# A change to a kernel

A Trainium2 kernel in raw Bass. Each change is traced through the code before it is run; then its result is given, and at the end why.

## The inputs

From the reference program:

~~~python
D_MODEL = 1024
BATCH = 1
SEQ = 1024
DEPTH = 2
CTX_LEN = 256
GRID_W = 64
D_BRANCH = D_MODEL // 2
N_EVEN = (DEPTH + 1) // 2
N_ODD = DEPTH // 2
POOL_WINDOWS = (2, 4, 8, 16)
POOL_GROUP = D_BRANCH // len(POOL_WINDOWS)
SHORT_CONV_W = 3
RWKV_HEAD = 64
RWKV_HEADS = D_BRANCH // RWKV_HEAD
D_DECAY_LORA = 32
D_AAA_LORA = 32
D_GATE_LORA = 96
CONF_CONV_W = 31
EVEN_IN = 6 * D_BRANCH
ODD_IN = 8 * D_BRANCH
NORM_EPS = 1e-6
LNX_EPS = 64e-5
CONF_LN_EPS = 1e-5
_first_inputs = first_inputs
_narrow_inputs = first_inputs
DEPTH_2 = 1
N_ATT_HEADS = 8
ATT_HEAD_DIM = 64
ATT_WIDTH = N_ATT_HEADS * ATT_HEAD_DIM
KV_LATENT = 128
IDX_HEADS = 4
IDX_DIM = 64
TOPK_MAX = 256
Q_BLOCK = 128
N_MLP_GROUPS = 8
MLP_GROUP_DIM = 64
MLP_WIDTH = N_MLP_GROUPS * MLP_GROUP_DIM
CHUNK = 128
MIX_WIDTH = ATT_WIDTH + MLP_WIDTH
D_FF = 2816
DEEPNORM_ALPHA = float((2 * DEPTH_2) ** 0.25)
DEEPNORM_BETA = float((8 * DEPTH_2) ** -0.25)
LN_EPS = 1e-5
_first_inputs_2 = second_inputs
def setup_inputs(seed=0):
    out = dict(first_inputs(seed))
    for name, value in second_inputs(seed + 1).items():
        if name != "x":
            out[name + "_2"] = value
    return out
def setup_inputs(seed=0):
    import zlib
    import numpy as np
    out = dict(_drawn_inputs(seed))
    spreads = {}
    factors = {'kv_norm_g_2': 2.745}
    for name, (base, spread) in spreads.items():
        noise = np.random.default_rng([zlib.crc32(name.encode()), seed]).standard_normal(out[name].shape)
        drawn = base * np.exp(spread * noise) if base else spread * noise
        out[name] = __import__('jax').numpy.asarray(drawn.astype(out[name].dtype))
    for name, factor in factors.items():
        out[name] = (out[name] * factor).astype(out[name].dtype)
    return out
~~~

## The kernel

This version passes the check below. Parts that the changes do not touch are left out, as marked.

~~~python
from contextlib import ExitStack, contextmanager
import itertools
import concourse.bass as bass
import numpy as np
from concourse import mybir
P = 128
D = 1024
KD = D // P
SEQ = 1024
CTX = 256
T = SEQ + CTX
DB = 512
JB = DB // P
# ... lines 14 to 26 left out
N_LEVELS = 6
HALF = 64
# ... lines 29 to 43 left out
class Link:
    def __init__(self, eng, sem):
        self.eng, self.sem, self.loop, self.here = eng, sem, 0, 0
    def __call__(self, ins):
        self.here += 1
        ins.then_inc(self.sem.h, 1)
# ... lines 50 to 63 left out
def program(nc, A):
# ... lines 65 to 80 left out
    with root:
        def sb(ctx, name, shape):
            return ctx.enter_context(nc.sbuf_tensor(name, shape, fp32))
        def sem(name):
            return Sem(nc, root, name)
        def two_views(ctx, name, shape, dtypes=(fp32, fp32r)):
# ... lines 87 to 89 left out
        PS = root.enter_context(nc.psum_tensor("PS", [P, 8 * 512], fp32))
        def bank(b, n=512, at=0):
            return PS[:, b * 512 + at:b * 512 + at + n]
# ... lines 93 to 185 left out
        class Parts:
            def __init__(self, ctx, name, kt, width):
                self.high = ctx.enter_context(nc.sbuf_tensor(f"{name}_high", [P, kt, width], fp32r))
                self.low = ctx.enter_context(nc.sbuf_tensor(f"{name}_low", [P, kt, width], fp32r))
# ... lines 190 to 193 left out
        class Weights:
            def __init__(self, ctx, name, kt):
                self.raw, self.raw_rest = two_views(ctx, f"{name}_raw", [P, 2, kt, P])
                self.high = ctx.enter_context(nc.sbuf_tensor(f"{name}_wh", [P, 2, kt, P], fp32r))
# ... lines 198 to 284 left out
        class Norm(Cut):
# ... lines 286 to 402 left out
            def on_act(self, act):
                for c, (t, w) in enumerate(self.chunks):
# ... lines 405 to 407 left out
                    for k in range(KD):
                        act.wait_ge(scaled.h, self.at(scaled) + self.count(c, k))
                        high = self.parts.high[:, k, t:t + w]
                        if self.bias is None:
                            ins = high_part(high, self.t(c, k))
                        else:
                            ins = nc.scalar.activation(high, self.t(c, k), ACT.Identity, bias=self.bias(k, c))
                        ins.then_inc(high_ready.h, 1)
# ... lines 416 to 418 left out
            def low(self, dve, c, k):
# ... lines 420 to 422 left out
                if self.bias is None:
                    ins = low_part(low, self.t(c, k), high)
                else:
                    ins = nc.vector.scalar_tensor_tensor(low, self.t(c, k), self.bias(k, c), high.bitcast(fp32),
                                                         ALU.add, ALU.subtract)
                ins.then_inc(parts_ready.h, 1)
# ... lines 429 to 482 left out
        def combine_stage(name, ring, w_dram, rhs, chunks, groups, update, squares, norm, primed, following, cut=Cut):
# ... lines 484 to 572 left out
        def in_e_stage(ring, parts, head, following):
# ... lines 574 to 589 left out
            def flat(t):
                return t[:, 0:SEQ].rearrange("p (l w) -> p l w", w=LINE), t[:, SEQ:T]
# ... lines 592 to 598 left out
            with ExitStack() as ctx:
# ... lines 600 to 611 left out
                with nc.Block("in_e") as block:
# ... lines 613 to 709 left out
                    def _(dve):
# ... lines 711 to 720 left out
                        def finish(m):
# ... lines 722 to 726 left out
                            if q == U:
                                if i == 0:
                                    dve.wait_ge(pool_step.h, pool_step.base + 1)
                                main, tail = zip(lines(pad, 8, LW), flat(psum(m)))
# ... lines 731 to 752 left out
                            elif q == GC:
# ... lines 754 to 756 left out
                                main, tail = zip(lines(cpad, 1, QL), flat(psum(m)), flat(yb))
# ... lines 758 to 760 left out
                                for tap in range(3):
                                    w = v("sconv_w", 4 * tap + i)
                                    for o, x in zip(flat(yb), lines(cpad, tap, QL)):
# ... lines 764 to 774 left out
                        def matvec(r):
                            dve.wait_ge(rest_in[r % 2].h, rest_in[r % 2].base + 16 * (r // 2 + 1))
                            for w in range(1 if r >= 24 else 2):
                                ins = nc.vector.tensor_tensor_reduce(
                                    out=junk, in0=slots[:, r % 2], in1=cs[:, w], scale=1.0, scalar=0.0, op0=ALU.mult,
                                    op1=ALU.add, accum_out=rest[:, r, w:w + 1])
                                if w == 0 and r < 24:
                                    link(ins)
                            ins.then_inc(rest_done.h, 1)
# ... lines 784 to 1111 left out
                            spread(j)
                        bonus_sums(JB - 1)
            loaded.base += 32
            for q in u_in:
                q.base += 16
            for q in gz_in:
                q.base += 32
            for q in gz_stored + bon_stored:
                q.base += 16 * (JB // 2)
            for q in (bon_part, bon_made, bon_summed, bon_ready):
                q.base += JB
        def scan_stage():
            NC = P // HALF
            MASKED = 6
            PRODUCTS = 16
            LOADS = 16 * 8
            PIECE_AT = (2, 6, 10, 12)
            CTX_TURNS, MAIN_TURNS = CTX // P, SEQ // P
            LAST = CTX_TURNS + MAIN_TURNS - 1
            LEVELS = N_LEVELS - 1
            T_DONE = 2 * 2 + 2 * 4 * (LEVELS - 1)
            X_DONE = 2 * 2 + 2 * 4 * (LEVELS - 2)
            XT_DONE = 2 * 4 * LEVELS
            M_STRICT, M_INCL, M_PAIR_T, M_EYE, M_QUAD, M_LEVELS = range(6)
            T_V, T_A, T_B, T_K = range(4)
            halves = [slice(0, HALF), slice(HALF, P)]
            with ExitStack() as ctx:
                tin = sb(ctx, "scan_tin", [P, 12, JB, P])
                AR = sb(ctx, "AR", [P, 2, 2, JB, NC, 2, HALF])
                Bc = sb(ctx, "Bc", [P, JB, NC, 2, HALF])
                Kc = sb(ctx, "Kc", [P, JB, NC, 2, HALF])
                Vc = sb(ctx, "Vc", [P, JB, NC, 2, HALF])
                cum = sb(ctx, "cum", [P, 2, JB, P])
                cex = sb(ctx, "cex", [P, 2, JB, P])
                E1 = sb(ctx, "E1", [P, 2, JB, P])
                tok = sb(ctx, "tok", [P, 2, 4, NC, JB, P])
                plog = sb(ctx, "plog", [P, 2, 2, 2, JB, NC])
                fold = sb(ctx, "fold", [P, 2, NC, 2, JB])
                LMB = sb(ctx, "LMB", [P, NC, 2 * JB, P])
                LMK = sb(ctx, "LMK", [P, NC, 2 * JB, P])
                X0 = sb(ctx, "X0", [P, NC, 2 * JB, HALF])
                XT0 = sb(ctx, "XT0", [P, NC, 2 * JB, HALF])
                X = sb(ctx, "X", [P, NC, 2 * JB, HALF])
# ... lines 1155 to 1170 stand in the diff
                reset_in = slot_in[1]
                ld_in, akk_in, rkv_in = landed[0:2], landed[2], landed[3]
                kab = v("k_a", 0, 4).unsqueeze(2).to_broadcast([P, JB, P])
                units = [(j, h, d) for j in range(JB) for h in range(2) for d in range(2)]
                def own_half(c, d):
                    return c if d == 0 else 1 - c
                def tokens(c, d):
                    return halves[own_half(c, d)]
                def two_banks(b, w=512):
                    return PS[:, b * 512:(b + 2) * 512].rearrange("p (b n) -> p b n", b=2)[:, :, 0:w]
                def unit_at(j, h):
                    return h * JB + j
                def all_turns(body):
                    for g in range(LAST + 1):
                        body(g, g % 2, None if g < CTX_TURNS else g - CTX_TURNS)
                with nc.Block("scan") as block:
                    @block.sync
                    def _(sp):
                        sp.dma_start(reset[:, :, :], A["reset"]).then_inc(reset_in.h, 16)
                        flat_in = scan_in[:].rearrange("a j p t -> p (a j) t")
                        to = tin[:, :].rearrange("p f j t -> p (f j) t")
                        PIECES = ((2, 1, 2, 0), (8, 1, 2, 1), (0, 2, 0, 0), (3, 1, 3, 0), (4, 2, 4, 0), (6, 2, 0, 1),
                                  (9, 1, 3, 1), (10, 2, 6, 1))
                        def load_turn(fwd, bwd, transposed=None, products=None):
                            for n, (lo, count, at, d) in enumerate(PIECES):
                                if n and transposed and n < 4:
                                    sp.wait_ge(S["transposed"], transposed + 2 * n)
                                elif n and products is not None:
                                    sp.wait_ge(S["products"], products + PIECE_AT[n - 4])
                                t = (fwd, bwd)[d]
                                sp.dma_start(to[:, lo * JB:(lo + count) * JB, :],
                                             flat_in[:, at * JB:(at + count) * JB, t:t + P]).then_inc(scan_in_sem.h, 16)
                        def load_first(lo, at, n, t, q):
                            sp.dma_start(to[:, lo * JB:(lo + n) * JB, :], flat_in[:, at * JB:(at + n) * JB, t:t + P])\
                                .then_inc(q.h, 16)
                        fwd, bwd = CTX_AT, CTX_AT + P
                        load_first(4, S_LD0, 1, fwd, ld_in[0])
                        load_first(10, S_LD1, 1, bwd, ld_in[1])
                        sp.dma_start(masks[:, :, :], A["masks"]).then_inc(loaded.h, 16)
                        load_first(5, S_A0, 1, fwd, akk_in)
                        load_first(3, S_KK, 1, fwd, akk_in)
                        load_first(11, S_A1, 1, bwd, akk_in)
                        load_first(9, S_KK, 1, bwd, akk_in)
# ... lines 1214 to 1222 left out
                    def _(dve):
                        link = Link(dve, dve_step)
                        r, k_, vv, kk, ld, aa = range(6)
                        def prepare(g, p):
# ... lines 1227 to 1275 left out
                            for d in range(2):
                                dve.wait_ge(S["exp_ready"], g * 2 + (d + 1))
                                for c in ((slice(0, NC),), (1, 0))[d]:
# ... lines 1279 to 1285 left out
                                    nc.vector.scalar_tensor_tensor(AR[:, p, 0, :, c, d], f(tin[:, 6 * d + kk]), -1.0,
                                                                   f(E1[:, d]), ALU.mult, ALU.mult)
                                    last = nc.vector.tensor_tensor(AR[:, p, 1, :, c, d], f(tin[:, 6 * d + r]),
# ... lines 1289 to 1293 left out
                        def body(g, p, out):
# ... lines 1295 to 1297 left out
                                for _ in range(n):
                                    next(steps, None)
                            def decayed(dst, c, b):
                                strict_incl = masks[:, M_STRICT:M_INCL + 1].rearrange("p q t -> p (q t)")
                                return nc.vector.copy_predicated(
                                    dst[:, c], strict_incl.unsqueeze(1).to_broadcast([P, 2 * JB, P]).bitcast(mybir.dt.int32),
                                    PS[:, b * 512:(b + 2) * 512].rearrange("p (u t) -> p u t", t=P))
                            def pairs_turned(c, b):
                                src = PS[:, b * 512:(b + 2) * 512].rearrange("p (u t) -> p u t", t=HALF)
                                return nc.vector.copy_predicated(
                                    XT0[:, c], masks[:, M_PAIR_T].unsqueeze(1).to_broadcast([P, 2 * JB, HALF])
                                    .bitcast(mybir.dt.int32), src[:, 0::2])
                            def pairs(c):
                                return nc.vector.transpose(X0[:, c].rearrange("p u t -> p (u t)"),
                                                           XT0[:, c].rearrange("p u t -> p (u t)"))
                            for c in range(NC):
                                dve.wait_ge(S["products"], g * PRODUCTS + 4 * (c + 1))
                                decayed(LMB, c, 4 * c)
                                pairs_turned(c, 4 * c).then_inc(S["masked"], 1)
                                dve.wait_ge(S["masked"], g * MASKED + 2 * c + 1)
                                pairs(c).then_inc(S["masked"], 1)
                            for lv in range(1, LEVELS + 1):
                                for c in range(NC):
                                    dve.wait_ge(S["t_done"], g * T_DONE + (2 + 2 * c if lv == 1 else
                                                                           4 + 8 * (lv - 2) + 4 * c + 4))
                                    if lv == 1:
                                        m = masks[:, M_QUAD].unsqueeze(1).to_broadcast([P, 2 * JB, HALF])
                                        ins = nc.vector.tensor_tensor(
                                            TT[:, c], bank(2 + 2 * c).rearrange("p (u t) -> p u t", t=HALF), m,
                                            ALU.mult)
                                    else:
                                        at = M_LEVELS + 2 * (lv - 2)
                                        m = masks[:, at:at + 2].unsqueeze(2).to_broadcast([P, 2, JB, HALF])
                                        by_head = lambda x: x.rearrange("p h (j t) -> p h j t", j=JB)
                                        ins = nc.vector.tensor_tensor(
                                            TT[:, c].rearrange("p (h j) t -> p h j t", h=2),
                                            by_head(two_banks(2 + 2 * c, 256)), m, ALU.mult)
                                    ins.then_inc(S["t_ready"], 1)
                                    if lv == 1:
                                        dve.wait_ge(S["products"], g * PRODUCTS + 4 * (NC + c + 1))
                                        decayed(LMK, c, 0).then_inc(S["masked"], 1)
                                    else:
                                        fill(2)
# ... lines 1341 to 1352 stand in the diff
                                st = ST[:, :, :, :]
                                link(nc.vector.tensor_tensor(st.rearrange("p d j v -> p d (j v)"),
                                                             st.rearrange("p d j v -> p d (j v)"), two_banks(2, 256),
                                                             ALU.add))
                                factor = fold[:, p, 1] if c == 0 else fold[:, 1 - p, 0]
                                nc.vector.tensor_tensor(st, st, factor.unsqueeze(3).to_broadcast([P, 2, JB, HALF]),
                                                        ALU.mult).then_inc(S["st_ready"], 1)
                        all_turns(body)
                        link.end()
                    @block.scalar
                    def _(act):
                        link = Link(act, act_step)
                        def exponentials(g, p, d):
                            act.wait_ge(S["cum_ready"], g * 2 + (d + 1))
                            link(nc.scalar.activation(E1[:, d], cex[:, d], ACT.Exp, scale=-EXP_HALF))
                            yield
                            link(nc.scalar.activation(cex[:, d], cum[:, d], ACT.Exp, scale=-EXP_HALF))
                            yield
                            nc.scalar.activation(cum[:, d], cum[:, d], ACT.Exp, scale=EXP_HALF)
                            yield
                            nc.scalar.activation(fold[:, p, :, d], fold[:, p, :, d], ACT.Exp, scale=-EXP_HALF)\
                                .then_inc(S["exp_ready"], 1)
                        def copy_turned(g, p, lo, hi):
                            for n in range(lo, hi):
                                act.wait_ge(S["transposed"], g * 8 + (n + 1))
                                nc.scalar.activation(tok[:, p, n // 2, n % 2].rearrange("p j k -> p (j k)"), bank(6 + n % 2),
                                                     ACT.Copy).then_inc(S["tok_ready"], 1)
                        def identities():
                            act.wait_ge(loaded.h, loaded.base + 16)
                            act.wait_ge(pool_step.h, pool_step.base + 2)
                            eye = masks[:, M_EYE].unsqueeze(1).to_broadcast([P, NC * 2 * JB, HALF])
                            for x in (LMB[:, :, :, 0:HALF].rearrange("p c u t -> p (c u) t"),
                                      X0[:, :].rearrange("p c u t -> p (c u) t"),
                                      XT0[:, :].rearrange("p c u t -> p (c u) t")):
                                nc.scalar.activation(x, eye, ACT.Copy)
                        act.wait_ge(stored[1].h, stored[1].base)
                        for d in range(2):
                            for _ in exponentials(0, 0, d):
                                pass
                            if d == 0:
                                identities()
                        copy_turned(0, 0, 0, 8)
                        def body(g, p, out):
                            last = g == LAST
                            exps = [iter(()) if last else exponentials(g + 1, 1 - p, d) for d in range(2)]
                            def move(dst, src, done, n, ready):
                                act.wait_ge(S[done], n)
                                nc.scalar.activation(dst, src, ACT.Copy).then_inc(S[ready], 1)
                            flat = lambda x, c: x[:, c].rearrange("p u t -> p (u t)")
                            def keep_turned(lo, hi):
                                if not last:
                                    copy_turned(g + 1, 1 - p, lo, hi)
                            for lv in range(1, LEVELS + 1):
                                for c in range(NC):
                                    by_head = lambda x: x[:, c].rearrange("p (h j) t -> p h (j t)", h=2)
                                    xt_n = g * XT_DONE + (8 * (lv - 1) + 4 * c + 4)
                                    if lv == 1:
                                        move(flat(X, c), bank(2 + 2 * c), "x_done", g * X_DONE + (2 + 2 * c), "x_ready")
                                        act.wait_ge(S["xt_done"], xt_n)
                                        nc.scalar.activation(by_head(XT)[:, 0], bank(6 + c, 256), ACT.Copy)
                                        nc.scalar.activation(by_head(XT)[:, 1], bank(3 + 2 * c, 256), ACT.Copy)\
                                            .then_inc(S["xt_ready"], 1)
                                    elif lv < LEVELS:
                                        move(by_head(X), two_banks(2 + 2 * c, 256), "x_done",
                                             g * X_DONE + (4 + 8 * (lv - 2) + 4 * c + 4), "x_ready")
                                        move(flat(XT, c), bank(6 + c), "xt_done", xt_n, "xt_ready")
                                    else:
                                        move(by_head(XT), two_banks(2 + 2 * c, 256), "xt_done", xt_n, "xt_ready")
                                    if lv == 2:
                                        move(flat(AKV, c), bank(c), "akv_done", g * (2 * NC) + (2 * c + 2), "akv_ready")
                                    if lv in (3, 4):
                                        for _ in range(2):
                                            next(exps[lv - 3], None)
# ... lines 1426 to 1435 stand in the diff
                                keep_turned(4 * c, 4 * c + 2)
                                if out is not None:
                                    act.wait_ge(S["o_done"], out * (4 * NC) + (4 * c + 4))
                                    for d in range(2):
                                        nc.scalar.activation(osb[:, d, :, tokens(c, d)],
                                                             bank(4 + d, 256, c * 256).rearrange("p (j t) -> p j t", j=JB),
                                                             ACT.Copy).then_inc(o_ready.h, 1)
                                keep_turned(4 * c + 2, 4 * c + 4)
                            if out is None:
                                return
                            act.wait_ge(o_ready.h, o_ready.base + out * 4 + 4)
                            for d in range(2):
                                t = out * P if d == 0 else out * -P + (SEQ - P)
                                act.dma_start(scan_out[d][:, :, t:t + P], osb[:, d]).then_inc(scan_stored.h, 16)
                        all_turns(body)
                        link.end()
                        act.wait_ge(scan_stored.h, scan_stored.base + 32 * MAIN_TURNS)
                    @block.gpsimd
                    def _(pool):
                        def join_values(g):
                            if g:
                                pool.wait_ge(scan_in_sem.h, g * LOADS + scan_in_sem.base)
                            else:
                                pool.wait_ge(rkv_in.h, rkv_in.base + 32)
                            for d in range(2):
                                for c in range(NC):
                                    nc.gpsimd.tensor_copy(Vc[:, :, c, d], tin[:, 6 * d + 2, :, tokens(c, d)])\
                                        .then_inc(S["v_ready"], 1)
                        for n, x in enumerate((plog[:, :, :, :, :, :], LMB[:, :, :, :], LMK[:, :, :, :], ST[:, :, :, :])):
                            nc.gpsimd.memset(x, 0.0).then_inc(pool_step.h, 1)
                        join_values(0)
                        def body(g, p, out):
                            if g != LAST:
                                join_values(g + 1)
                        all_turns(body)
                    @block.tensor
                    def _(pe):
                        def turn_over(g, p, lo, hi):
                            if lo == 0:
                                for d in range(2):
                                    pe.wait_ge(S["prepared"], g * 2 + (d + 1))
                                pe.wait_ge(S["v_ready"], g * 4 + 4)
                            for n in range(lo, hi):
# ... lines 1479 to 1481 left out
                                for j in range(JB):
                                    src = (Vc[:, j], AR[:, p, 0, j], Bc[:, j], Kc[:, j])[m][:, c]
                                    ins = nc.tensor.transpose(bank(6 + n % 2, P, j * P), src.rearrange("p d t -> p (d t)"),
                                                              ident[:, :])
                                ins.then_inc(S["transposed"], 1)
                        turn_over(0, 0, 0, 8)
                        def body(g, p, out):
                            last_turn = g == LAST
                            first_turn = g == 0
                            def decayed_products(c, src, b, done):
                                for j, h, d in units:
                                    hp, dp = halves[h], halves[d]
                                    ins = nc.tensor.matmul(bank(b + h, P, j * P)[dp], src[hp, j, c, d],
                                                           AR[hp, p, :, j, c, d], start=True, stop=True)
                                    if j == JB - 1:
                                        ins.then_inc(S[done], 1)
                            def within(b, lhsT, rhs_, done):
                                for j, h, d in units:
                                    u, dp = unit_at(j, h), halves[d]
                                    ins = nc.tensor.matmul(bank(b, HALF, u * HALF)[dp], lhsT[dp, u], rhs_(dp, u, j, h),
                                                           start=True, stop=True)
                                    if j == JB - 1 and h == 1:
                                        ins.then_inc(S[done], 1)
                            def spread(place, src, lhsT, rhs_, done):
                                for j, h, d in units:
                                    u, at = unit_at(j, h), halves[src(h, d)]
                                    b, n, to = place(h, d)
                                    ins = nc.tensor.matmul(bank(b, HALF, (n + j) * HALF)[halves[to]], lhsT[at, u],
                                                           rhs_[at, u], start=True, stop=True)
                                    if j == JB - 1:
                                        ins.then_inc(S[done], 1)
                            same = lambda h, d: d
                            crossed = lambda h, d: d ^ h
                            def t_products(lv, c):
                                if lv == 1:
                                    pe.wait_ge(S["masked"], g * MASKED + 2 * (c + 1))
                                    within(2 + 2 * c, LMB[:, c, :, 0:HALF], lambda dp, u, j, h: X0[dp, c, u], "t_done")
                                    return
                                if lv == 2:
                                    pe.wait_ge(S["xt_ready"], g * (2 * LEVELS) + (c + 1))
                                pe.wait_ge(S["x_ready"], g * (2 * (LEVELS - 1)) + (2 * (lv - 2) + c + 1))
                                spread(lambda h, d: (2 + 2 * c + h, 0, d ^ h), same, LMB[:, c, :, 0:HALF], X[:, c], "t_done")
                            def x_products(lv, c):
# ... lines 1525 to 1527 left out
                                        pe.wait_ge(S["tok_ready"], g * 8 + 8)
                                else:
                                    pe.wait_ge(S["xt_ready"], g * (2 * LEVELS) + (2 * (lv - 2) + c + 1))
                                pe.wait_ge(S["t_ready"], g * (2 * LEVELS) + (2 * (lv - 1) + c + 1))
                                if lv == 1:
                                    within(2 + 2 * c, XT0[:, c], lambda dp, u, j, h: TT[dp, c, u], "x_done")
                                    spread(lambda h, d: ((6 + c, 3 + 2 * c)[h], 0, d ^ h), same, TT[:, c], XT0[:, c],
                                           "xt_done")
                                elif lv < LEVELS:
                                    spread(lambda h, d: (2 + 2 * c + h, 0, d), crossed, XT[:, c], TT[:, c], "x_done")
                                    spread(lambda h, d: (6 + c, h * JB, d ^ h), crossed, TT[:, c], XT[:, c], "xt_done")
                                else:
                                    spread(lambda h, d: (2 + 2 * c + h, 0, d), crossed, TT[:, c], XT[:, c], "xt_done")
                            decayed_products(0, Bc, 0, "products")
                            if out is not None:
                                pe.wait_ge(o_ready.h, o_ready.base + out * 4)
                            decayed_products(1, Bc, 4, "products")
                            pe.wait_ge(S["masked"], g * MASKED + 1)
                            decayed_products(0, Kc, 0, "products")
                            if not first_turn:
                                pe.wait_ge(S["st_ready"], g * NC)
                            t_products(1, 0)
                            t_products(1, 1)
                            x_products(1, 0)
                            pe.wait_ge(S["masked"], g * MASKED + 5)
                            decayed_products(1, Kc, 0, "products")
                            x_products(1, 1)
                            for lv in range(2, LEVELS + 1):
                                for c in range(NC):
                                    t_products(lv, c)
                                if lv == 2:
                                    for c in range(NC):
                                        if c == 0:
                                            pe.wait_ge(S["masked"], g * MASKED + 6)
                                        within(c, LMK[:, c, :, 0:HALF],
                                               lambda dp, u, j, h: tok[dp, p, T_V, c, j, halves[h]], "akv_done")
                                for c in range(NC):
                                    x_products(lv, c)
                            def across(b, lhsT, rhs_, done, inc, start=True, stop=True, begin=False, at=0):
                                for j, h, d in units:
                                    hp = halves[h]
                                    ins = nc.tensor.matmul(bank(b + d, HALF, at + j * HALF)[hp], lhsT(j, h, d), rhs_(j, h, d),
                                                           start=start if not begin else j == 0, stop=stop,
                                                           skip_group_check=True)
# ... lines 1572 to 1601 stand in the diff
                                                               AR[hp, p, 1, j, c, d], start=j == 0,
# ... lines 1603 to 1608 stand in the diff
                                    across(2, lambda j, h, d: tok[halves[d], p, T_K, c, j, halves[h]],
                                           lambda j, h, d: tok[halves[d], p, T_V, c, j, halves[h]], None, False,
                                           stop=False, begin=True)
                                pe.wait_ge(S["sa_ready"], g * NC + (c + 1))
                                if not end:
                                    across(2, lambda j, h, d: tok[halves[d], p, T_B, c, j, halves[h]],
                                           lambda j, h, d: SA[halves[d], c, unit_at(j, h)], "u_done", True, start=False)
                                if out is not None:
                                    pe.wait_ge(S["r_done"], out * (2 * NC) + (2 * c + 2))
                                    across(o_bank, lambda j, h, d: tok[halves[d], p, T_V, c, j, halves[h]],
                                           lambda j, h, d: LMK[halves[d], c, unit_at(j, h), HALF:P], None, False,
                                           start=False, stop=False, at=c * 256)
                                    across(o_bank, lambda j, h, d: SA[halves[d], c, unit_at(j, h)],
                                           lambda j, h, d: LMB[halves[d], c, unit_at(j, h), HALF:P], "o_done", True,
                                           start=False, at=c * 256)
                                if not last_turn:
                                    turn_over(g + 1, 1 - p, 4 * c + 2, 4 * c + 4)
                        all_turns(body)
            loaded.base += 16
            reset_in.base += 16
            for q in ld_in:
                q.base += 16
            akk_in.base += 64
            rkv_in.base += 32
            slot_in[0].base += LOADS * LAST
            pool_step.base += 4
            stored[0].base += 32 * MAIN_TURNS
            o_ready.base += 4 * MAIN_TURNS
        def rwkv_out_stage(yT, ring, following):
            OF, OB, BON, GZ = range(4)
            NH = 2 * JB
            turns = [(c, j) for c in range(2) for j in range(JB)]
            row_in, side_in = landed, slot_in
            rows_added, rows_centred, rows_kept, heads_summed = norm_done, mean_done, sq_done, sum_done
            heads_spread, rows_scaled = cen_done, y_ready
            with ExitStack() as ctx:
                tin = sb(ctx, "ro_tin", [P, JB, 4, SEQ])
                o = sb(ctx, "ro_o", [P, JB, SEQ])
                sq = sb(ctx, "ro_sq", [P, 2, SEQ])
                rstd = sb(ctx, "ro_rstd", [NH, SEQ])
                centre = sb(ctx, "ro_centre", [P, P])
                head_ones = sb(ctx, "ro_head_ones", [P, P])
                heads_in = sb(ctx, "ro_heads_in", [P, JB, NH])
# ... lines 1652 to 1994 left out
        def ffn_stage(name, ring, w_up, w_down, head, norm, is_last, following):
            KH = KD // 2
# ... lines 1997 to 2040 left out
            with ExitStack() as ctx:
# ... lines 2042 to 2053 left out
                halves = [(s, k) for s in range(2) for k in (0, KH)]
                slots = [more[:, n] for n in range(3)] + [ring.raw[:, s, k:k + KH] for s, k in halves]
                slots += [ring.low_raw[:, s, k:k + KH] for s, k in halves]
                rests = [more_rest[:, n] for n in range(3)] + [ring.raw_rest[:, s, k:k + KH] for s, k in halves]
                rests += [ring.low[:, s, k:k + KH] for s, k in halves]
                highs = [ring.high[:, s, k:k + KH] for s, k in halves]
# ... lines 2060 to 2102 left out
                def down_at(u):
                    if u >= KF - 2:
                        n = 2 * (u - (KF - 2))
                        flat = lambda x: x.rearrange("p i (m t) -> p (i m) t", t=P)
                        return flat(xr[:, T2, n:n + 2]), flat(xh[:, T2, n:n + 2]), flat(xl[:, T2, n:n + 2])
# ... lines 2108 to 2112 left out
                with nc.Block(name) as block:
# ... lines 2114 to 2260 left out
                    def _(act):
                        def x_part(o, i, n):
                            high, bias = row(xh, o, i), row_bias(o, i)
                            if bias is None:
                                ins = high_part(high, row_source(o, i))
                            else:
                                ins = nc.scalar.activation(high, row_source(o, i), ACT.Identity, bias=bias)
                            ins.then_inc(x_high.h, 1)
# ... lines 2269 to 2379 left out
                    def _(dve):
                        def x_rest(o, i, n):
                            dve.wait_ge(x_high.h, x_high.base + n + 1)
                            high, low, bias = row(xh, o, i), row(xl, o, i), row_bias(o, i)
                            if bias is None:
                                ins = low_part(low, row_source(o, i), high)
                            else:
                                ins = nc.vector.scalar_tensor_tensor(low, row_source(o, i), bias, high.bitcast(fp32), ALU.add,
                                                                     ALU.subtract)
                            ins.then_inc(x_low.h, 1)
# ... lines 2390 to 2562 left out
        def mixer_stage(mT, ring, head, following):
# ... lines 2564 to 2590 left out
            with ExitStack() as mixer:
# ... lines 2592 to 2641 left out
                with ExitStack() as ctx:
# ... lines 2643 to 2665 left out
                    with nc.Block("in_2") as block:
# ... lines 2667 to 2688 left out
                        def _(pe):
# ... lines 2690 to 2701 left out
                            def unit(u):
# ... lines 2703 to 2707 left out
                                hp = slice(h % 2 * 64, h % 2 * 64 + 64)
                                nc.tensor.matmul(bank(UNIT_BANKS[u % 4], w), mT[hp, h // 2, b * P:b * P + P],
                                                 mT[hp, 2 + h % 2, t:t + w], start=True, stop=True)\
# ... lines 2711 to 2841 left out
                        def _(dve):
# ... lines 2843 to 2845 left out
                            def add_unit(u):
# ... lines 2847 to 2849 left out
                                if h == 0:
                                    ins = nc.vector.tensor_scalar(out, rl[:, u % 4, 0:w], wis[:, b, 0:1], None, ALU.mult)
                                else:
                                    ins = nc.vector.scalar_tensor_tensor(out, rl[:, u % 4, 0:w], wis[:, b, h:h + 1], out,
                                                                         ALU.mult, ALU.add)
                                ins.then_inc(S["unit_summed"], 1)
# ... lines 2856 to 2871 left out
                            for m, _ in enumerate(steps):
                                if m == 3:
                                    dve.wait_ge(S["mx_loaded"], 16 * 5)
                                    ws = scratch(4, 4).rearrange("p k (g t) -> p k g t", g=2)
                                    for g in range(2):
                                        ins = nc.vector.tensor_tensor(ws[:, :, g, :], ws[:, :, g, :],
                                                                      tri.unsqueeze(1).to_broadcast([P, 4, P]),
                                                                      ALU.mult)
                                    ins.then_inc(S["ws_masked"], 1)
# ... lines 2881 to 2970 left out
                with nc.Block("attention") as block:
# ... lines 2972 to 2979 left out
                    def _(pe):
                        def score(p):
# ... lines 2982 to 2987 left out
                            for c in range(0, (b + 1) * P, 512):
                                w = min(512, (b + 1) * P - c)
                                for i in range(2):
                                    at, hp = row_at(2 * p + i) + c, slice(64 * i, 64 * i + 64)
                                    last = nc.tensor.matmul(PS[:, at:at + w], mT[hp, j, b * P:b * P + P],
                                                            keys[hp, j, c:c + w], start=True, stop=True)
# ... lines 2994 to 3334 left out
    before = (i[:, None] < i[None, :])
# ... lines 3336 to 3346 left out
    both = lambda m: np.concatenate([m, m.T]) * 1.0
# ... lines 3348 to 3413 left out
~~~

## The check

Each version is built for the chip and then run in the instruction-level simulator with its race detector on. The run must end, and the outputs must be finite and agree with the reference within bounds. A version can fail by a data race, a semaphore race, a deadlock, NaN or inf, wrong values, a read of memory that it has not written, or a refusal by the build. The simulator fills memory that was never written with NaN and refuses most reads of bytes that still belong to an earlier tile. The race detector takes semaphore waits and drains, with what follows from them, as order. Queue order serves between TensorE's matmuls and transposes, except in the row-tile case below; on another engine it does not order a compute instruction's write after an earlier compute instruction's read, whatever the distance. It also counts as data races, when nothing orders them, two engines on one PSUM bank and 32-partition quadrant, reads included; two matmuls from different row tiles of one tiling mode into one bank and quadrant; and two Pool instructions in which different Q7 cores both read or both write the same 16 partitions, the cores being counted from each operand's start partition. A wait on an engine's compute instruction covers its earlier compute instructions. Most reads of SBUF or PSUM bytes last written under another tensor's name are refused, padding included.

## Change 1, to the kernel above

~~~diff
--- before.py
+++ after.py
@@ -1155,16 +1155,15 @@
                 XT = sb(ctx, "XT", [P, NC, 2 * JB, HALF])
                 TT = sb(ctx, "TT", [P, NC, 2 * JB, HALF])
                 AKV = sb(ctx, "AKV", [P, NC, 2 * JB, HALF])
-                UV = sb(ctx, "UV", [P, NC, 2 * JB, HALF])
+                Z = sb(ctx, "Z", [P, NC, 2 * JB, HALF])
                 SA = sb(ctx, "SA", [P, NC, 2 * JB, HALF])
-                WT = sb(ctx, "WT", [P, NC, 2, JB, HALF])
                 ST = sb(ctx, "ST", [P, 2, JB, HALF])
                 osb = sb(ctx, "osb", [P, 2, JB, P])
                 reset = sb(ctx, "reset", [P, JB, P])
                 masks = sb(ctx, "masks", [P, M_LEVELS + 2 * (LEVELS - 1), HALF])
                 names = ("cum_ready", "exp_ready", "prepared", "v_ready", "transposed", "tok_ready", "products", "masked",
                          "t_done", "t_ready", "x_done", "x_ready", "xt_done", "xt_ready", "akv_done", "akv_ready",
-                         "wt_done", "wt_ready", "uv_done", "uv_ready", "sa_done", "sa_ready", "r_done", "u_done", "st_ready",
+                         "z_done", "z_ready", "sa_done", "sa_ready", "r_done", "u_done", "st_ready",
                          "o_done")
                 S = {n: sem(n).h for n in names}
                 scan_stored, scan_in_sem = stored[0], slot_in[0]
@@ -1341,12 +1340,15 @@
                             for _ in steps:
                                 pass
                             for c in range(NC):
-                                dve.wait_ge(S["uv_ready"], g * NC + (c + 1))
-                                dve.wait_ge(S["sa_done"], g * (4 * NC) + (4 * c + 4))
-                                nc.vector.tensor_tensor(SA[:, c].rearrange("p (h u) t -> p h (u t)", h=2),
+                                dve.wait_ge(S["akv_ready"], g * NC + (c + 1))
+                                dve.wait_ge(S["z_done"], g * (4 * NC) + (4 * c + 4))
+                                nc.vector.tensor_tensor(Z[:, c].rearrange("p (h u) t -> p h (u t)", h=2),
                                                         two_banks(0, 256),
-                                                        UV[:, c].rearrange("p (h u) t -> p h (u t)", h=2),
-                                                        ALU.add).then_inc(S["sa_ready"], 1)
+                                                        AKV[:, c].rearrange("p (h u) t -> p h (u t)", h=2),
+                                                        ALU.add).then_inc(S["z_ready"], 1)
+                                dve.wait_ge(S["sa_done"], g * (2 * NC) + (2 * c + 2))
+                                nc.vector.tensor_copy(SA[:, c].rearrange("p u t -> p (u t)"), bank(c))\
+                                    .then_inc(S["sa_ready"], 1)
                                 if last and c == NC - 1:
                                     return
                                 dve.wait_ge(S["u_done"], g * (4 * NC) + (4 * c + 4))
@@ -1426,10 +1428,6 @@
                                 for e in exps[0:max(lv - 2, 0)]:
                                     for _ in e:
                                         pass
-                            for c in range(NC):
-                                move(WT[:, c].rearrange("p d j t -> p d (j t)"), two_banks(2 + 2 * c, 256), "wt_done",
-                                     g * (4 * NC) + (4 * c + 4), "wt_ready")
-                                move(flat(UV, c), bank(6 + c), "uv_done", g * (2 * NC) + (2 * c + 2), "uv_ready")
                             if out:
                                 act.wait_ge(scan_stored.h, out * 32 + scan_stored.base)
                             for c in range(NC):
@@ -1572,30 +1570,26 @@
                                     if inc and j == JB - 1:
                                         ins.then_inc(S[done], 1)
                             for c in range(NC):
-                                pe.wait_ge(S["xt_ready"], g * (2 * LEVELS) + (2 * (LEVELS - 1) + c + 1))
-                                across(2 + 2 * c, lambda j, h, d: tok[halves[d], p, T_A, c, j, halves[h]],
-                                       lambda j, h, d: XT[halves[d], c, unit_at(j, h)], "wt_done", True)
-                                pe.wait_ge(S["akv_ready"], g * NC + (c + 1))
-                                within(6 + c, XT[:, c], lambda dp, u, j, h: AKV[dp, c, u], "uv_done")
-                            for c in range(NC):
                                 end = last_turn and c == NC - 1
                                 o_bank = 4
                                 if c == 0:
-                                    pe.wait_ge(S["wt_ready"], g * NC + 2)
-                                    pe.wait_ge(S["uv_ready"], g * NC + 2)
+                                    pe.wait_ge(S["akv_ready"], g * NC + 2)
                                     if not first_turn:
                                         pe.wait_ge(S["st_ready"], g * NC)
                                 else:
+                                    pe.wait_ge(S["sa_ready"], g * NC + c)
                                     pe.wait_ge(S["st_ready"], g * NC + c)
                                 for j, h, d in units:
                                     hp, dp = halves[h], halves[d]
-                                    ins = nc.tensor.matmul(bank(h, HALF, j * HALF)[dp], WT[hp, c, d, j], ST[hp, d, j],
+                                    ins = nc.tensor.matmul(bank(h, HALF, j * HALF)[dp], AR[hp, p, 0, j, c, d], ST[hp, d, j],
                                                            start=True, stop=True)
                                     if j == JB - 1:
-                                        ins.then_inc(S["sa_done"], 1)
+                                        ins.then_inc(S["z_done"], 1)
                                 if out is not None:
                                     if c:
                                         pe.wait_ge(o_ready.h, o_ready.base + out * 4 + 2)
+                                    else:
+                                        pe.wait_ge(S["xt_ready"], (g + 1) * (2 * LEVELS))
                                     for j, h, d in units:
                                         hp = halves[h]
                                         ins = nc.tensor.matmul(bank(o_bank + d, HALF, c * 256 + j * HALF)[hp], ST[hp, d, j],
@@ -1603,6 +1597,9 @@
                                                                stop=False, skip_group_check=True)
                                         if j == JB - 1 and d == 1:
                                             ins.then_inc(S["r_done"], 1)
+                                pe.wait_ge(S["z_ready"], g * NC + (c + 1))
+                                pe.wait_ge(S["xt_ready"], g * (2 * LEVELS) + (2 * (LEVELS - 1) + c + 1))
+                                within(c, XT[:, c], lambda dp, u, j, h: Z[dp, c, u], "sa_done")
                                 if not last_turn:
                                     turn_over(g + 1, 1 - p, 4 * c, 4 * c + 2)
                                 if not end:
~~~

### Trace

**1. The hunks, in order.**
- Buffers: `UV` becomes `Z` with the same shape. `WT` [P, NC, 2, JB, HALF] goes. Semaphores `wt_done`, `wt_ready`, `uv_done`, `uv_ready` go; `z_done`, `z_ready` come.
- Vector: one add into `SA` becomes an add into `Z` (banks 0-1 plus `AKV`), then a copy of `bank(c)` into `SA`. The `sa_done` target falls from 4 to 2 per chunk.
- Scalar: the moves of `WT` (banks 2-5) and `UV` (banks 6-7) go.
- Tensor: the `wt`/`uv` products go. The state product takes `AR[hp, p, 0, j, c, d]` and increments `z_done`. Waits on `akv_ready`, `sa_ready` and `xt_ready` are added.
- Tensor: `within(c, XT[:, c], Z, "sa_done")` is added before `turn_over`.

**2. Space and names.** SBUF falls by `WT`: 2·2·4·64·4 = 4096 bytes per partition. Semaphores fall by two. No printed line still uses `WT` or `UV`. The lines of `prepare` that are left out are not judged.

**3. Is the algebra the same?** The old value was (XTᵀ·tokA)·ST + XTᵀ·AKV; the new one is XTᵀ·(tokA·ST + AKV). `turn_over` transposes `AR[:, p, 0, j]` chunk c to make tokA, with partitions (d t) and columns the channels. So `AR[hp, p, 0, j, c, d]` as the stationary operand, transposed by the matmul, gives tokens by channels, which is `tok[halves[d], p, T_A, c, j, halves[h]]`. Contraction is over `hp`, and `ST[hp, d, j]` starts on the same half. Output is 64×64 at `dp`. The two forms agree up to rounding.

**4. Layout.** The state product writes bank h, column j·64. `two_banks(0, 256)` against `Z[:, c]` split as (h u) puts it at u = h·4 + j, which is `unit_at(j, h)`. `within` reads `Z[dp, c, u]` and writes column u·64 of `bank(c)`, and the copy takes all 512 columns in that order. The final `XT` has its rows at half d, from `spread(lambda h, d: (2 + 2 * c + h, 0, d) ...)`, so `XT[dp]` and `Z[dp]` share a half. The add has one PSUM input and the copy writes SBUF, both in fp32: legal for VectorE.

**5. Counts.** LEVELS = 5, NC = 2, JB = 4.
- `z_done`: at j = 3 there are four (h, d) pairs, so 4 per chunk. Targets are 4 and 8 at g = 0, and 40+4, 40+8 at g = 5.
- `sa_done`: `within` increments at j = 3, h = 1 for d = 0, 1, so 2 per chunk. Targets are 2 and 4 at g = 0; 22 and 24 at g = 5; 38 and 40 at g = 9, the last.
- `z_ready`, `sa_ready`: one per chunk, targets 2g + c + 1.
- `xt_ready`: 10 per turn. 10g + 8 + c + 1 means the level-5 move of chunk c, and 10(g+1) means both.
- `akv_ready`: 2 per turn. Vector wants 2g + c + 1 and Tensor wants 2g + 2.

**6. Banks 0-1 through a turn.** Does anything overlap? `akv_done` products fill them, Scalar copies them to `AKV`, and Tensor waits `akv_ready` ≥ 2g + 2 before the state product of c = 0. Vector waits `z_done`, reads both banks and increments `z_ready`. Tensor waits that before `within` writes `bank(0)`. Vector waits `sa_done`, copies and increments `sa_ready`. Chunk 1 opens with `pe.wait_ge(S["sa_ready"], g * NC + c)`. After chunk 1, Tensor meets `sa_ready` ≥ 2g + 2 before the next turn's `decayed_products(0, Bc, 0, ...)`. Every change of engine has its semaphore.

**7. Row tiles.** The state product uses row tile h in bank h, so no bank mixes tiles. `within` uses row tile d at partitions `dp`, so no quadrant mixes tiles. Between the two, bank 0's partitions 64-127 go from row tile 0 (h = 0) to row tile 1 (d = 1). The PSUM page of the Trainium skill says two row tiles must not write one bank and quadrant together, and queue order does not serve here. The `z_ready` wait follows completion of the state product, so it orders them. The reverse change at chunk 1 is held by `sa_ready`, and so is the next turn's first write to bank 1.

**8. Banks 2-5 after the removed `wt_ready`.** Level 5 leaves XT results in banks 2-3 (c = 0) and 4-5 (c = 1), which Scalar copies out. Bank 4-5 writers: the output product at c = 0 comes after the new `else` wait, `(g + 1) * (2 * LEVELS)`, which covers both copies. In the context turns (`out is None`) the next writer is `decayed_products(1, Bc, 4, ...)` of the following turn, after chunk 1's `xt_ready` wait. Bank 2-3 writer: `across(2, ... T_K ...)` follows chunk 0's `xt_ready` wait. Vector's earlier reads of these banks for `TT` were already awaited through `t_ready` in `x_products(5, c)`. Row-tile changes from `spread` to `across` are closed by the same waits.

**9. Banks 6-7 after the removed `uv_ready`.** Their last level use is at lv = 4, copied to `XT`. `x_products(5, c)` waits `xt_ready` ≥ 10g + 6 + c + 1, so both copies are done before `turn_over` writes n = 0, 1. Lines 1479-1481 are left out, but these reads are covered without them.

**10. Reuse of SBUF operands.**
- `AR[:, p, 0]` is now read late in turn g. `prepare` rewrites that parity during turn g + 1, after Vector has met turn g's `z_done`.
- `AKV` is rewritten by Scalar after the next `akv_done`, which Tensor issues after meeting `z_ready`.
- `Z` is rewritten after the earlier `sa_done`. `SA` is rewritten after a `sa_done` of the next turn, behind Tensor's earlier reads.
- `XT` is next written after the next turn's `xt_done`, behind `within`.
- `ST` is updated after `u_done`, behind both the state and output products.

**11. First turn.** Is `ST` cleared before Tensor reads it? The Pool memset of `ST` precedes `join_values(0)`, and `turn_over(0, ...)` waits `v_ready` ≥ 4. A wait on an engine's compute instruction covers its earlier compute instructions. `AR` is covered by `prepared`, `Z` by `z_ready`.

**12. Cycles.** Vector finishes `steps` before the chunk loop, so `prepared` is out before `turn_over`. The waits directly before the add that signals `z_ready` are `akv_ready` and `z_done`. Scalar finishes its levels with no wait on the chunk loop, so `xt_ready` comes. At chunk 0 Tensor issues `o_done` before `turn_over(2..4)`, and Scalar consumes in the order n = 0, 1, `o_done`, n = 2, 3. Chunk 1's `o_ready` wait is therefore met. At g = 9 Vector returns after the last `SA` copy, which feeds the last output product. No cycle appears.

**13. Weighing.** No fault was found. The riskiest new access is `within(c, XT[:, c], ...)` writing a bank that a different row tile has just filled and Vector has just read; `pe.wait_ge(S["z_ready"], g * NC + (c + 1))` closes it. What remains is a wait in the omitted part of `prepare`. The version is expected to pass.

Verdict before the run: it passes the check (chance of passing: 92 in 100).

### Result

The version passed the check. It also gave the right result on a Trainium2 chip.

## Why change 1 passed

A near version failed with a data race:

~~~text
PsumBankConflict: PSUM bank conflict (core 0): PE WRITE(PS) and the earlier Activation READ(PS) both use PSUM bank 4, partitions 0-31, and nothing orders them: the earlier instruction is Activation instruction #491 and engine PE is only synchronized with Activation instructions through #489.
Prior Instruction I-8836 : ACT Activation wait:S[xt_done]>=120 out=[dt.float32@XT_set+512:[[1024, 128], [1, 512]]] in=[dt.float32@PS_set+2048:[[4096, 128], [512, 2], [1, 256]], 0, 1, 0] func=ActivationFunctionType.Copy  update:S[xt_ready]++1
[cut]
~~~

From that version to this one:

~~~diff
--- before.py
+++ after.py
@@ -1589,4 +1589,6 @@
                                     if c:
                                         pe.wait_ge(o_ready.h, o_ready.base + out * 4 + 2)
+                                    else:
+                                        pe.wait_ge(S["xt_ready"], (g + 1) * (2 * LEVELS))
                                     for j, h, d in units:
                                         hp = halves[h]
~~~

The tightest place is banks 4-5 at chunk 0 of a turn with output. Level 5's chunk 1 leaves its `XT` result there, and Scalar copies it out with `move(by_head(XT), two_banks(2 + 2 * c, 256), ...)`. Then the output product writes `bank(o_bank + d, ...)` with `o_bank = 4`.

Before, waits that the change deletes protected this. The deleted loop of `wt` and `uv` products waited on `xt_ready` for chunk 0 and then chunk 1, all before the output product. `pe.wait_ge(S["wt_ready"], g * NC + 2)` covered the copies as well. The `WT` moves stood behind the `XT` copies on Scalar's queue, and a wait on an engine's compute instruction covers its earlier compute instructions. The change deletes that loop, those moves and the `wt_ready` wait. The `xt_ready` wait that now precedes `within` stands after the output product and, for chunk 0, asks only for chunk 0's copy.

The near version lacks the `else` wait. Its message names the pair: the Scalar read that waits `S[xt_done]>=120`, which is 40·2 + 32 + 4 + 4, so g = 2, level 5, c = 1, the first turn with output; and a TensorE write to bank 4. TensorE's last `xt_ready` target was 28, the level-4 copy. The `else` wait asks for 30, both level-5 copies.

The deciding rule is in the PSUM page and the message: two engines on one bank and quadrant need an order. The other bank reuses that the change alters are closed by `z_ready`, `sa_ready`, `akv_ready` and `xt_ready`.

The trace in hindsight. Step 8 decided it: it took up the removed `wt_ready`, found the output product as the next writer of banks 4-5 and closed it with `(g + 1) * (2 * LEVELS)`. The near version's message confirms that this line is needed. Step 13 names another access as the riskiest, `within` after a row-tile change, which the `z_ready` wait does close. Steps 2, 9 and 10 touch left-out lines: `prepare`, and lines 1479-1481 of `turn_over`. The pass settles both in the simulator. The chip run, reported separately, gave the right result.

To carry over. When a change deletes a PSUM evacuation and deletes or moves the waits around it, list every earlier read on that engine which those waits also covered, and check that the next writer of each of those banks still waits for it.
